# Index-helper tidying in the conv and merge stages, and one uniform head loop in the peer stage across scalar, tensor and vector engines

A Trainium2 kernel in raw Bass, reviewed for correctness before it was run.

## The reference

~~~python
import functools
import jax, jax.numpy as jnp
from jax import lax
import numpy as np
D_MODEL = 1024
BATCH = 1
SEQ = 1024
DEPTH = 1
DEC_BATCH = 8
DEC_SEQ = 4
PAST_LEN = 4096
PAGE_SIZE = 128
N_HEADS = 16
HEAD_DIM = 64
N_KV_HEADS = 4
GROUP = N_HEADS // N_KV_HEADS
WINDOW = 128
ATTN_BLOCK = 128
ROPE_THETA = 10000.0
Q_W = N_HEADS * HEAD_DIM
KV_W = N_KV_HEADS * HEAD_DIM
D_CONV = 1024
CONV_WIDTH = 3
PEER_HEADS = 8
N_KEYS = 128
N_EXPERTS = N_KEYS * N_KEYS
PEER_TOPK = 16
PEER_QDIM = 256
PEER_HALF = PEER_QDIM // 2
PEER_BLOCK = 128
IN_SIZES = (Q_W, KV_W, KV_W, D_CONV, D_CONV, D_CONV, D_MODEL, D_MODEL)
D_IN = Q_W + 2 * KV_W + 3 * D_CONV + 2 * D_MODEL
EPS = 1e-6
NEG = -1e30
kernel_name = 'hybrid_swa_shortconv_peer_adaln_step'
def rms_norm(x, g):
    xf = x.astype(jnp.float32)
    y = xf * lax.rsqrt(jnp.mean(xf * xf, axis=-1, keepdims=True) + EPS)
    return (y * g.astype(jnp.float32)).astype(x.dtype)
def rope(x, pos):
    half = HEAD_DIM // 2
    inv = jnp.power(jnp.float32(ROPE_THETA), -jnp.arange(half, dtype=jnp.float32) / half)
    ang = pos.astype(jnp.float32)[:, None] * inv[None, :]
    cos = jnp.cos(ang)[:, None, :]
    sin = jnp.sin(ang)[:, None, :]
    x1 = x[..., :half].astype(jnp.float32)
    x2 = x[..., half:].astype(jnp.float32)
    return jnp.concatenate([x1 * cos - x2 * sin, x2 * cos + x1 * sin], axis=-1).astype(x.dtype)
def in_projection(h, w_in, q_norm, k_norm, pos):
    z = h @ w_in
    parts = []
    start = 0
    for n in IN_SIZES:
        parts.append(z[..., start:start + n])
        start += n
    q, k, v, b_gate, c_gate, x_conv, g_attn, g_conv = parts
    bsz, s = h.shape[0], h.shape[1]
    q = rope(rms_norm(q.reshape(bsz, s, N_HEADS, HEAD_DIM), q_norm), pos)
    k = rope(rms_norm(k.reshape(bsz, s, N_KV_HEADS, HEAD_DIM), k_norm), pos)
    v = v.reshape(bsz, s, N_KV_HEADS, HEAD_DIM)
    u = c_gate * x_conv
    return q, k, v, u, b_gate, g_attn, g_conv
def sink_attend(q, k, v, valid, sinks):
    s = jnp.einsum('...qkgd,...skd->...kgqs', q, k).astype(jnp.float32) * (HEAD_DIM ** -0.5)
    s = jnp.where(valid, s, jnp.float32(NEG))
    sink = sinks.astype(jnp.float32).reshape(N_KV_HEADS, GROUP)[:, :, None]
    m = jnp.maximum(jnp.max(s, axis=-1), sink)
    p = jnp.exp(s - m[..., None])
    denom = jnp.sum(p, axis=-1) + jnp.exp(sink - m)
    probs = (p / denom[..., None]).astype(v.dtype)
    return jnp.einsum('...kgqs,...skd->...qkgd', probs, v)
def swa_prompt(q, k, v, sinks):
    bsz, s = q.shape[0], q.shape[1]
    nb = s // ATTN_BLOCK
    qb = q.reshape(bsz, nb, ATTN_BLOCK, N_KV_HEADS, GROUP, HEAD_DIM)
    kb = k.reshape(bsz, nb, ATTN_BLOCK, N_KV_HEADS, HEAD_DIM)
    vb = v.reshape(bsz, nb, ATTN_BLOCK, N_KV_HEADS, HEAD_DIM)
    def band(t):
        prev = jnp.concatenate([jnp.zeros_like(t[:, :1]), t[:, :-1]], axis=1)
        return jnp.concatenate([prev, t], axis=2)
    blk = jnp.arange(nb)[:, None]
    qpos = blk * ATTN_BLOCK + jnp.arange(ATTN_BLOCK)[None, :]
    kpos = (blk - 1) * ATTN_BLOCK + jnp.arange(2 * ATTN_BLOCK)[None, :]
    diff = qpos[:, :, None] - kpos[:, None, :]
    valid = (diff >= 0) & (diff <= WINDOW) & (kpos[:, None, :] >= 0)
    o = sink_attend(qb, band(kb), band(vb), valid[:, None, None], sinks)
    return o.reshape(bsz, s, Q_W)
def swa_sample(q, k, v, win_k, win_v, sinks):
    bsz, t = q.shape[0], q.shape[1]
    L = win_k.shape[1]
    ka = jnp.concatenate([win_k, k], axis=1)
    va = jnp.concatenate([win_v, v], axis=1)
    qpos = PAST_LEN + jnp.arange(t)
    kpos = PAST_LEN - L + jnp.arange(L + t)
    diff = qpos[:, None] - kpos[None, :]
    valid = (diff >= 0) & (diff <= WINDOW)
    o = sink_attend(q.reshape(bsz, t, N_KV_HEADS, GROUP, HEAD_DIM), ka, va, valid, sinks)
    return o.reshape(bsz, t, Q_W), ka[:, -L:], va[:, -L:]
def causal_conv(ext, w, t):
    y = ext[:, 0:t] * w[0]
    for j in range(1, CONV_WIDTH):
        y = y + ext[:, j:j + t] * w[j]
    return y
def peer(h, w_pq, sub_keys, u, v):
    lead = h.shape[:-1]
    tok = h.reshape(-1, D_MODEL)
    n = tok.shape[0]
    nb = -(-n // PEER_BLOCK)
    tok = jnp.pad(tok, ((0, nb * PEER_BLOCK - n), (0, 0))).reshape(nb, PEER_BLOCK, D_MODEL)
    def block(tb):
        q = (tb @ w_pq).reshape(PEER_BLOCK, PEER_HEADS, 2, PEER_HALF)
        s = jnp.einsum('thpd,hpkd->thpk', q, sub_keys)
        sv, si = lax.top_k(s, PEER_TOPK)
        cand = (sv[:, :, 0, :, None] + sv[:, :, 1, None, :]).reshape(PEER_BLOCK, PEER_HEADS, PEER_TOPK * PEER_TOPK)
        cs, ci = lax.top_k(cand, PEER_TOPK)
        i1 = jnp.take_along_axis(si[:, :, 0], ci // PEER_TOPK, axis=-1)
        i2 = jnp.take_along_axis(si[:, :, 1], ci % PEER_TOPK, axis=-1)
        e = i1 * N_KEYS + i2
        g = jax.nn.softmax(cs.astype(jnp.float32), axis=-1).astype(tb.dtype)
        ue = jnp.take(u, e, axis=0)
        a = jax.nn.gelu(jnp.einsum('td,thkd->thk', tb, ue))
        ve = jnp.take(v, e, axis=0)
        return jnp.einsum('thk,thkd->td', g * a, ve)
    out = lax.map(block, tok)
    return out.reshape(-1, D_MODEL)[:n].reshape(lead + (D_MODEL,))
def trunk_layer(x, c, pos, win_k, win_v, conv_buf, w_ada, b_ada, norm1, w_in, q_norm, k_norm,
                sinks, conv_w, w_attn_o, w_conv_o, w_out, norm2, w_peer_q, sub_keys, peer_u, peer_v):
    mod = (jax.nn.silu(c) @ w_ada + b_ada)[:, None, :]
    sh1, sc1, gt1, sh2, sc2, gt2 = jnp.split(mod, 6, axis=-1)
    t = x.shape[1]
    h = rms_norm(x, norm1) * (1 + sc1) + sh1
    q, k, v, u, b_gate, g_attn, g_conv = in_projection(h, w_in, q_norm, k_norm, pos)
    if win_k is None:
        attn = swa_prompt(q, k, v, sinks)
        new_k, new_v = k[:, -WINDOW:], v[:, -WINDOW:]
        ext = jnp.pad(u, ((0, 0), (CONV_WIDTH - 1, 0), (0, 0)))
    else:
        attn, new_k, new_v = swa_sample(q, k, v, win_k, win_v, sinks)
        ext = jnp.concatenate([conv_buf, u], axis=1)
    conv_y = causal_conv(ext, conv_w, t)
    new_conv = ext[:, -(CONV_WIDTH - 1):]
    merged = jax.nn.sigmoid(g_attn) * (attn @ w_attn_o) + jax.nn.sigmoid(g_conv) * ((b_gate * conv_y) @ w_conv_o)
    x = x + gt1 * (merged @ w_out)
    h2 = rms_norm(x, norm2) * (1 + sc2) + sh2
    x = x + gt2 * peer(h2, w_peer_q, sub_keys, peer_u, peer_v)
    return x, new_k, new_v, new_conv
def setup_inputs(seed: int = 0) -> dict:
    key = jax.random.key(seed)
    ks = jax.random.split(key, 24)
    f = jnp.float32
    nrm = lambda k, shp, s: jax.random.normal(k, shp, f) * s
    return {
        'x_prompt': nrm(ks[0], (BATCH, SEQ, D_MODEL), 1.0),
        'x_sample': nrm(ks[1], (DEC_BATCH, DEC_SEQ, D_MODEL), 1.0),
        'c_prompt': nrm(ks[2], (BATCH, D_MODEL), 1.0),
        'c_sample': nrm(ks[3], (DEC_BATCH, D_MODEL), 1.0),
        'cache_win_k': nrm(ks[4], (DEPTH, DEC_BATCH, WINDOW, N_KV_HEADS, HEAD_DIM), 1.0),
        'cache_win_v': nrm(ks[5], (DEPTH, DEC_BATCH, WINDOW, N_KV_HEADS, HEAD_DIM), 1.0),
        'state_conv': nrm(ks[6], (DEPTH, DEC_BATCH, CONV_WIDTH - 1, D_CONV), 0.5),
        'w_ada': nrm(ks[7], (DEPTH, D_MODEL, 6 * D_MODEL), 0.5 * D_MODEL ** -0.5),
        'b_ada': nrm(ks[8], (DEPTH, 6 * D_MODEL), 0.01),
        'norm1': 1.0 + nrm(ks[9], (DEPTH, D_MODEL), 0.02),
        'w_in': nrm(ks[10], (DEPTH, D_MODEL, D_IN), D_MODEL ** -0.5),
        'q_norm': 1.0 + nrm(ks[11], (DEPTH, HEAD_DIM), 0.02),
        'k_norm': 1.0 + nrm(ks[12], (DEPTH, HEAD_DIM), 0.02),
        'attn_sinks': nrm(ks[13], (DEPTH, N_HEADS), 0.5),
        'conv_w': nrm(ks[14], (DEPTH, CONV_WIDTH, D_CONV), CONV_WIDTH ** -0.5),
        'w_attn_o': nrm(ks[15], (DEPTH, Q_W, D_MODEL), Q_W ** -0.5),
        'w_conv_o': nrm(ks[16], (DEPTH, D_CONV, D_MODEL), D_CONV ** -0.5),
        'w_out': nrm(ks[17], (DEPTH, D_MODEL, D_MODEL), D_MODEL ** -0.5),
        'norm2': 1.0 + nrm(ks[18], (DEPTH, D_MODEL), 0.02),
        'w_peer_q': nrm(ks[19], (DEPTH, D_MODEL, PEER_HEADS * PEER_QDIM), D_MODEL ** -0.5),
        'peer_sub_keys': nrm(ks[20], (DEPTH, PEER_HEADS, 2, N_KEYS, PEER_HALF), PEER_HALF ** -0.5),
        'peer_u': nrm(ks[21], (DEPTH, N_EXPERTS, D_MODEL), D_MODEL ** -0.5),
        'peer_v': nrm(ks[22], (DEPTH, N_EXPERTS, D_MODEL), PEER_HEADS ** -0.5),
    }
def reference(x_prompt, x_sample, c_prompt, c_sample, cache_win_k, cache_win_v, state_conv,
              w_ada, b_ada, norm1, w_in, q_norm, k_norm, attn_sinks, conv_w, w_attn_o, w_conv_o,
              w_out, norm2, w_peer_q, peer_sub_keys, peer_u, peer_v):
    pos_p = jnp.arange(x_prompt.shape[1])
    pos_s = PAST_LEN + jnp.arange(x_sample.shape[1])
    yp, ys = x_prompt, x_sample
    kp_l, vp_l, cp_l, ks_l, vs_l, cs_l = [], [], [], [], [], []
    for l in range(DEPTH):
        lw = (w_ada[l], b_ada[l], norm1[l], w_in[l], q_norm[l], k_norm[l], attn_sinks[l], conv_w[l],
              w_attn_o[l], w_conv_o[l], w_out[l], norm2[l], w_peer_q[l], peer_sub_keys[l], peer_u[l], peer_v[l])
        yp, kp, vp, cp = trunk_layer(yp, c_prompt, pos_p, None, None, None, *lw)
        ys, kss, vss, css = trunk_layer(ys, c_sample, pos_s, cache_win_k[l], cache_win_v[l], state_conv[l], *lw)
        kp_l.append(kp); vp_l.append(vp); cp_l.append(cp)
        ks_l.append(kss); vs_l.append(vss); cs_l.append(css)
    win_k_prompt = jnp.stack(kp_l)
    win_v_prompt = jnp.stack(vp_l)
    conv_prompt = jnp.stack(cp_l)
    win_k_sample = jnp.stack(ks_l)
    win_v_sample = jnp.stack(vs_l)
    conv_sample = jnp.stack(cs_l)
    return (yp, ys, win_k_prompt, win_v_prompt, conv_prompt, win_k_sample, win_v_sample, conv_sample)
_drawn_inputs = setup_inputs
def setup_inputs(seed=0):
    import zlib
    import numpy as np
    out = dict(_drawn_inputs(seed))
    spreads = {}
    factors = {'b_ada': 3.142, 'q_norm': 8.0, 'k_norm': 3.129, 'attn_sinks': 64.0, 'norm2': 6.605}
    for name, (base, spread) in spreads.items():
        noise = np.random.default_rng([zlib.crc32(name.encode()), seed]).standard_normal(out[name].shape)
        drawn = base * np.exp(spread * noise) if base else spread * noise
        out[name] = __import__('jax').numpy.asarray(drawn.astype(out[name].dtype))
    for name, factor in factors.items():
        out[name] = (out[name] * factor).astype(out[name].dtype)
    return out
~~~

## The kernel before

This version passed the check below.

Parts that the change does not touch are left out, as marked.

~~~python
from contextlib import ExitStack
import numpy as np
import concourse.bass as bass
from concourse import mybir
ALU = mybir.AluOpType
ACT = mybir.ActivationFunctionType
F32 = mybir.dt.float32
F32R = mybir.dt.float32r
U32 = mybir.dt.uint32
AX = mybir.AxisListType.X
P = 128
D = 1024
DK = D // P
SEQ = 1024
DEC_B, DEC_T = 8, 4
NS = DEC_B * DEC_T
T = SEQ + NS
NT = SEQ // P
PAST = 4096
NH, NKV, HD = 16, 4, 64
GRP = NH // NKV
NQK = NH + NKV
WIN = 128
KVW = NKV * HD
QKVW = NH * HD + 2 * KVW
QKW = NQK * HD
CB = T // 3
PH, TOPK, NKEYS, PHALF = 8, 16, 128, 128
EPS = 1e-6
SCALE = HD ** -0.5
NEG = -1e30
GELU_A, GELU_B = 0.7978845608028654, 0.044715
NMOD = 12
RING = 8
BATCH = 4
SLOTS = PH * TOPK
# ... lines 37 to 59 left out
class Memory:
    def __init__(self, nc, ctx):
        self.nc, self.ctx = nc, ctx
    def sb(self, name, shape, dt=F32):
        return self.ctx.enter_context(self.nc.sbuf_tensor(name, shape, dt))
    def ps(self, name, shape):
        return self.ctx.enter_context(self.nc.psum_tensor(name, shape, F32))
    def sem(self, name):
        return self.ctx.enter_context(self.nc.semaphore(name))
def mods_stage(nc, d, ident, hT, attnT):
    with ExitStack() as ctx:
        m = Memory(nc, ctx)
        NR = 1 + DEC_B
# ... lines 73 to 135 left out
def qkv_attn_stage(nc, d, ident, w_qkv, hT, attnT, qk_s, v_s):
    with ExitStack() as ctx:
# ... lines 138 to 160 left out
        S = [m.sb(f"S{b}", [P, GRP, 2 * P]) for b in range(2)]
        PT = m.sb("PT", [P, GRP, 2, P])
# ... lines 163 to 189 left out
        UT = 9
        LAST = NT - 1
# ... lines 192 to 249 left out
        def _(act):
            act.wait_ge(consts, 3)
            def square_x(i, rows):
                act.wait_ge(x_loaded, 16 * (i + 1))
                if later(i):
                    act.wait_ge(psT_full, use_h(i - 1))
                nc.scalar.activation(h[0:rows, :], x[0:rows, :], ACT.Square, accum_out=ss[0:rows, :]).then_inc(x_squared, 1)
            def move_T(dst, src, use):
                act.wait_ge(psT_full, use)
# ... lines 259 to 275 left out
            def exp_group(i, g):
                act.wait_ge(max_ready, NKV * i + g + 1)
                for j in range(GRP):
                    hd = g * GRP + j
                    nc.scalar.activation(S[g % 2][:, j, :], S[g % 2][:, j, :], ACT.Exp, bias=nm[:, hd:hd + 1],
                                         accum_out=rsum[:, hd:hd + 1]).then_inc(exps, 1)
                nc.scalar.activation(es[:, g * GRP:(g + 1) * GRP], ds_[:, g * GRP:(g + 1) * GRP], ACT.Exp).then_inc(exps, 1)
            for i in range(2):
                square_x(i, P)
# ... lines 285 to 316 left out
        def _(pool):
# ... lines 318 to 328 left out
            def copy_hT(i, rows):
                hold(pool, psT_free, use_h(i))
                cols = slice(SEQ, T) if rows == NS else tile_cols(i)
                nc.gpsimd.tensor_copy(hT[:, :, cols], hTc[:, :, 0:rows]).then_inc(hT_copied, 1)
            def head_rms_of(i, rows):
                hold(pool, qk_summed, i + 1)
# ... lines 335 to 372 left out
        def _(dve):
# ... lines 374 to 383 left out
            def sum_squares(i, rows):
                r = slice(0, rows)
                dve.wait_ge(qk_squared, i + 1)
                if later(i):
                    dve.wait_ge(head_rms, i)
                nc.vector.tensor_reduce(ssh[r, :], heads(sq, r), AX, ALU.add).then_inc(qk_summed, 1)
            def norm_heads(i, rows):
                r = slice(0, rows)
                dve.wait_ge(head_rms, i + 1)
                dve.wait_ge(qk_summed, i + 1)
                nc.vector.tensor_tensor(heads(sq, r), heads(qkv, r), bc(rsh[r, :].unsqueeze(2), [rows, NQK, HD]), ALU.mult).then_inc(qkv_read, 1)
                dve.wait_ge(qkv_read, i + 1)
                nc.vector.tensor_tensor(sq[r, :], sq[r, :], gain[r, :], ALU.mult).then_inc(gained, 1)
# ... lines 397 to 458 left out
        def _(pe):
            pe.wait_ge(d["ident_loaded"], 16)
            pe.wait_ge(consts, 3)
            def turn(srcs, use, width=P, rows=P):
                if not (isinstance(use, int) and use == 1):
                    hold(pe, psT_free, use - 1)
# ... lines 465 to 547 left out
def sample_stage(nc, d, ident, qk_s, v_s, attnT, w, hT, h_hi, h_lo):
    R = GRP * DEC_T
    KN = WIN + DEC_T
    with ExitStack() as ctx:
# ... lines 552 to 560 left out
        S = m.sb("S_s", [R, DEC_B, NKV, KN])
        mx, ds_, es, den, rden = (m.sb(n, [R, DEC_B, NKV]) for n in ("mx_s", "ds_s", "es_s", "den_s", "rden_s"))
        PT = [m.sb(f"PT_s{b}", [P, NKV, R]) for b in range(2)]
        PN = [m.sb(f"PN_s{b}", [DEC_T, NKV, R]) for b in range(2)]
# ... lines 565 to 599 left out
        def _(act):
            def exps(b):
                act.wait_ge(shifted, 2 * (b + 1))
                nc.scalar.activation(S[:, b], S[:, b], ACT.Exp).then_inc(exped, 1)
                nc.scalar.activation(es[:, b], ds_[:, b], ACT.Exp).then_inc(exped, 1)
            act.wait_ge(q_turned, 1)
            for g in range(NKV):
                nc.scalar.activation(qT[:, :, g, :, :].rearrange("p b h t -> p h b t"),
                                     psA[0:HD, g * GRP:(g + 1) * GRP, :].rearrange("p h (b t) -> p h b t", t=DEC_T), ACT.Copy).then_inc(q_moved, 1)
            act.wait_ge(kn_turned, 1)
            nc.scalar.activation(kn[:], psK[0:HD, :, 0:NS], ACT.Copy).then_inc(k_moved, 1)
# ... lines 611 to 660 left out
        def _(pe):
            for n in range(NH):
                mm = nc.tensor.transpose(psA[0:HD, n, :], qk_s[:, n * HD:(n + 1) * HD], ident[0:NS, 0:NS])
            mm.then_inc(q_turned, 1)
            for n in range(NKV):
                mm = nc.tensor.transpose(psK[0:HD, n, 0:NS], qk_s[:, (NH + n) * HD:(NH + n + 1) * HD], ident[0:NS, 0:NS])
            mm.then_inc(kn_turned, 1)
            pe.wait_ge(cache_loaded, 64)
            pe.wait_ge(q_moved, NKV)
            for b in range(DEC_B):
                pe.wait_ge(k_moved, b + 1)
# ... lines 672 to 698 left out
class Weights:
# ... lines 700 to 707 left out
    def load(self, sp, n, q):
        if not (isinstance(n, int) and n < 2):
            sp.wait_ge(self.lo_ready, n - 1)
        sp.dma_start(self.raw[q][:], self.dram[n]).then_inc(self.loaded[q], 16)
    def split_hi(self, nc, act, n, q, turn):
        act.wait_ge(self.loaded[q], 16 * (turn + 1))
        if not (isinstance(n, int) and n < 2):
            act.wait_ge(self.block_done, 3 * (n - 1))
        nc.scalar.activation(self.hi[q][:], self.raw[q][:], ACT.Copy).then_inc(self.hi_ready, 1)
    def split_lo(self, nc, dve, n, q):
        dve.wait_ge(self.hi_ready, n + 1)
        nc.vector.tensor_tensor(self.lo[q][:], self.raw[q][:], self.hi[q][:].bitcast(F32), ALU.subtract).then_inc(self.lo_ready, 1)
    def multiply(self, nc, out, q, hi, lo, cols):
        passes = [(self.hi[q], hi), (self.hi[q], lo), (self.lo[q], hi)]
        for k in range(DK):
            for n, (w, x) in enumerate(passes):
                mm = nc.tensor.matmul(out, w[:, k, :], x[:, k, cols], start=(k == 0 and n == 0), stop=(k == DK - 1 and n == 2))
        mm.then_inc(self.block_done, 1)
def pairs(eng, body, chunks=DK):
    for b in range(2):
        body(b, b, 0)
# ... lines 729 to 733 left out
BLOCK_COLS = [slice(j * CB, (j + 1) * CB) for j in range(3)]
CONV_PARTS = 5
MERGE_PARTS = 2
CONV_UNITS = CONV_PARTS * DK
def conv_stage(nc, d, h_hi, h_lo, yT, w):
    with ExitStack() as ctx:
# ... lines 740 to 747 left out
        new = m.sb("conv_new", [P, DK, 2 + 2 * DEC_B])
        banks = [m.ps(f"conv_bank{j}", [P, 512]) for j in range(6)]
        s = m.sem
        small_loaded, zeroed = s("small_loaded"), s("zeroed")
        c_moved, u_ready = s("c_moved"), s("u_ready")
        gate_done, gate_stored = s("gate_done"), [s(f"gate_stored{g}") for g in range(2)]
        conv_step, y_ready, state_placed, tail_saved, tail_stored = s("conv_step"), s("y_ready"), s("state_placed"), s("tail_saved"), s("tail_stored")
        block = ctx.enter_context(nc.Block())
        TAIL = SEQ - 2 * CB
        def unit(c, b, i, p):
            m_ = CONV_PARTS * b + p
            return CONV_PARTS * c + p, m_ % 2, CONV_PARTS * i + m_ // 2
        def done(c, p, j):
            return 3 * (CONV_PARTS * c + p) + j + 1
        def bank(b, p, j):
            return banks[(3 * (CONV_PARTS * b + p) + j) % 6]
        @block.sync
        def _(sp):
            for dst, name in ((cw, "conv_wT"), (state, "stateT")):
                sp.dma_start(dst[:], d[name]).then_inc(small_loaded, 16)
            def chunk(c, b, i):
                for p in range(CONV_PARTS):
                    n, q, _ = unit(c, b, i, p)
                    w.load(sp, n + 2, q)
                    if p >= 3:
                        sp.wait_ge(gate_done, 6 * c + 3 * (p - 2))
                        sp.dma_start(d["gates"][p - 3, one_of(c)].rearrange("a p n -> p (a n)"), th[p - 3][:]).then_inc(gate_stored[p - 3], 16)
            pairs(sp, chunk)
            sp.wait_ge(tail_saved, 2 * DK)
            sp.dma_start(d["conv_new"], new[:]).then_inc(tail_stored, 16)
            sp.wait_ge(tail_stored, 16)
            for g in range(2):
                sp.wait_ge(gate_stored[g], 16 * DK)
        @block.tensor
        def _(pe):
            pe.wait_ge(d["h_split"], 2)
            def chunk(c, b, i):
                first = isinstance(c, int) and c == 0
                for p in range(CONV_PARTS):
                    n, q, _ = unit(c, b, i, p)
                    pe.wait_ge(w.lo_ready, n + 1)
                    for j in range(3):
                        if p == 0 and not first:
                            pe.wait_ge(gate_done, 6 * (c - 1) + 3 + j + 1)
                        if p == 1 and not first:
                            pe.wait_ge(y_ready, 4 * (c - 1) + j + 1 + (j == 2))
                        if p == 2:
                            pe.wait_ge(c_moved, 3 * c + j + 1)
                        if p == 3:
                            pe.wait_ge(u_ready, 3 * c + j + 1)
                        if p == 4:
                            pe.wait_ge(gate_done, 6 * c + j + 1)
                        w.multiply(nc, bank(b, p, j)[:, 0:CB], q, h_hi, h_lo, BLOCK_COLS[j])
            pairs(pe, chunk)
        @block.scalar
        def _(act):
            w.split_hi(nc, act, 0, 0, 0)
            def chunk(c, b, i):
                first = isinstance(c, int) and c == 0
                for p in range(CONV_PARTS):
                    n, q, _ = unit(c, b, i, p)
                    w.split_hi(nc, act, n + 1, 1 - q, CONV_PARTS * i + (CONV_PARTS * b + p + 1) // 2)
                    if p in (2, 3) and not first:
                        act.wait_ge(gate_stored[p - 2], 16 * c)
                    for j in range(3):
                        if p == 0:
                            act.wait_ge(w.block_done, done(c, p, j))
                            if not first:
                                act.wait_ge(u_ready, 3 * c)
                            nc.scalar.activation(csb[:, BLOCK_COLS[j]], bank(b, p, j)[:, 0:CB], ACT.Copy).then_inc(c_moved, 1)
# ... lines 818 to 835 left out
        def _(dve):
            w.split_lo(nc, dve, 0, 0)
            dve.wait_ge(small_loaded, 32)
            dve.wait_ge(zeroed, 2)
            def chunk(c, b, i):
                st = Steps(dve, conv_step, base=7 * c)
                one = one_of(c)
                y = lambda lo, hi: yT[:, one, lo:hi].rearrange("p a n -> p (a n)")
                def split(p):
                    n, q, _ = unit(c, b, i, p)
                    w.split_lo(nc, dve, n + 1, 1 - q)
                split(0)
                split(1)
                if not (isinstance(c, int) and c < 2):
                    dve.wait_ge(tail_saved, 2 * (c - 1))
                for j in range(3):
                    dve.wait_ge(c_moved, 3 * c + j + 1)
                    dve.wait_ge(w.block_done, done(c, 1, j))
                    cg, xp = csb[:, BLOCK_COLS[j]], bank(b, 1, j)
# ... lines 855 to 876 left out
                for j in range(3):
                    dve.wait_ge(w.block_done, done(c, 4, j))
                    width = CB if j < 2 else TAIL
                    cols = (j * CB, j * CB + width)
                    nc.vector.tensor_tensor(y(*cols), y(*cols), bank(b, 4, j)[:, 0:width], ALU.mult).then_inc(y_ready, 1)
                nc.vector.tensor_tensor(y(SEQ, T), ys[:].rearrange("p b t -> p (b t)"), bank(b, 4, 2)[:, TAIL:CB], ALU.mult).then_inc(y_ready, 1)
            pairs(dve, chunk)
def merge_stage(nc, d, full, hi, lo, w, w_out):
    with ExitStack() as ctx:
# ... lines 886 to 897 left out
        def _(sp):
            for g in range(2):
                sp.dma_start(th[g][:], d["gates"][g, 0]).then_inc(gate_loaded[g], 16)
            def chunk(c, b, i, last=False):
                for p in range(MERGE_PARTS):
                    if not last:
# ... lines 904 to 929 left out
                        else:
                            pe.wait_ge(gated[p], 3 * (c - 1) + j + 1)
                        w.multiply(nc, banks[p][j][:, 0:CB], p, hi[p], lo[p], BLOCK_COLS[j])
            pairs(pe, chunk)
        @block.scalar
        def _(act):
            def split(p):
                for j in range(3):
                    nc.scalar.activation(hi[p][:, :, BLOCK_COLS[j]], full[p][:, :, BLOCK_COLS[j]], ACT.Copy).then_inc(src_hi[p], 1)
            def turn(c, i, p):
                n = CONV_UNITS + 2 * c + p + 1
                w.split_hi(nc, act, n, 1 - p, (CONV_UNITS // 2) + c + p)
            split(0)
            turn(0, 0, 0)
            split(1)
            turn(0, 0, 1)
            with act.Fori(1, DK - 1) as c:
                turn(c, c, 0)
                turn(c, c, 1)
            turn(DK - 1, 0, 0)
        @block.vector
        def _(dve):
            def split(p):
                for j in range(3):
                    dve.wait_ge(src_hi[p], j + 1)
                    cols = BLOCK_COLS[j]
                    nc.vector.tensor_tensor(lo[p][:, :, cols], full[p][:, :, cols], hi[p][:, :, cols].bitcast(F32), ALU.subtract).then_inc(src_lo[p], 1)
            def chunk(c, b, i, first=False, last=False):
                if first:
                    split(0)
# ... lines 960 to 965 left out
                for j in range(3):
                    cols = BLOCK_COLS[j]
                    dve.wait_ge(w.block_done, done(c, 0, j))
                    nc.vector.scalar_tensor_tensor(out[b][:, cols], th[0][:, cols], 1.0, banks[0][j][:, 0:CB], ALU.add, ALU.mult).then_inc(gated[0], 1)
                if not last:
                    w.split_lo(nc, dve, CONV_UNITS + 2 * c + 2, 0)
                dve.wait_ge(gate_loaded[1], 16 * (c + 1))
                for j in range(3):
                    cols = BLOCK_COLS[j]
                    dve.wait_ge(w.block_done, done(c, 1, j))
                    nc.vector.scalar_tensor_tensor(th[1][:, cols], th[1][:, cols], 1.0, banks[1][j][:, 0:CB], ALU.add, ALU.mult).then_inc(gated[1], 1)
                    dve.wait_ge(gated[1], 3 * c + j + 1)
                    nc.vector.tensor_tensor(out[b][:, cols], out[b][:, cols], th[1][:, cols], ALU.add).then_inc(merged, 1)
            chunk(0, 0, 0, first=True)
            chunk(1, 1, 0)
# ... lines 981 to 984 left out
            chunk(DK - 1, 1, DK // 2 - 1, last=True)
def residual_stage(nc, d, ident, w, w_pq):
    with ExitStack() as ctx:
        m = Memory(nc, ctx)
# ... lines 989 to 1006 left out
        block = ctx.enter_context(nc.Block())
        def tiles(eng, body):
            for b in range(2):
                body(b, b, P, 0)
# ... lines 1011 to 1016 left out
        def _(sp):
            def load(i, b, rows):
                if not early(i, 2):
                    sp.wait_ge(y_mult, i - 1)
                cols = slice(SEQ, T) if rows == NS else tile_cols(i)
                sp.dma_start(mT[b][:, :, 0:rows], d["mergedT"][:, :, cols]).then_inc(mT_loaded[b], 16)
                if not early(i, 2):
                    sp.wait_ge(x1_ready, i - 1)
                sp.dma_start(x[b][0:rows, :], d["x"][tile_rows(i, rows), :]).then_inc(in_loaded[b], 16)
            def store(i, b, rows):
# ... lines 1027 to 1030 left out
                dst = d["h2T"][one, :, :].rearrange("a p (k n) -> p (a k) n", n=P)
                sp.dma_start(dst[:, :, 0:rows], h2T[b][:, :, 0:rows]).then_inc(out_stored[b], 16)
            load(0, 0, P)
            load(1, 1, P)
# ... lines 1035 to 1052 left out
        def _(pe):
            pe.wait_ge(d["w_out_loaded"], 16)
            pe.wait_ge(half_set, 1)
            def mult(i, b, rows, k):
# ... lines 1057 to 1063 left out
                mm.then_inc(y_mult, 1)
            def turn(i, b, rows):
                pe.wait_ge(h2_ready, i + 1)
                if not early(i, 1):
# ... lines 1068 to 1083 left out
        def _(act):
            def body(i, b, rows, k):
                act.wait_ge(x1_ready, i + 1)
                nc.scalar.activation(h2[b][0:rows, :], x1[b][0:rows, :], ACT.Square, accum_out=ss[0:rows, :]).then_inc(x1_squared, 1)
                act.wait_ge(turned, i + 1)
                nc.scalar.activation(h2T[b][:, :, 0:rows], psT[:, :, 0:rows], ACT.Copy).then_inc(h2T_ready, 1)
            for b in range(2):
                body(b, b, P, 0)
# ... lines 1092 to 1129 left out
def peer_stage(nc, d, ident, w):
    with ExitStack() as ctx:
# ... lines 1132 to 1169 left out
        q_mult, q_moved, q_turned, qT_moved, key_mult, keys_moved = s("q_mult"), s("q_moved3"), s("q_turned3"), s("qT_moved"), s("key_mult"), s("keys_moved")
        top_step, pick_step, softmax_in, exp_done, ids_ready, gates_ready = s("top_step"), s("pick_step"), s("softmax_in"), s("exp_done"), s("ids_ready"), s("gates_ready")
        staged, slot_free, dotted, gelu_step, gelu_in, tanh_done, coef_ready, diag_ready = s("staged"), s("slot_free"), s("dotted"), s("gelu_step"), s("gelu_in"), s("tanh_done"), s("coef_ready"), s("diag_ready")
        gathered = [s(f"gathered{r}") for r in range(RING)]
        folded = s("folded")
        h2_taken, y_step, y_ready = s("h2_taken"), s("y_step"), s("y_ready")
        block = ctx.enter_context(nc.Block())
        NB = TOPK // BATCH
        FOLDS = P // NS
        def heads(eng, unit, t, rows, next_rows):
            loops = PH // 2 - (next_rows == NS)
            with eng.Fori(0, loops) as hp:
                for b in range(2):
                    unit(PH * t + 2 * hp + b, 2 * hp + b, b, rows, next_rows, False)
            for h in range(2 * loops, PH):
                unit(PH * t + h, h, h % 2, rows, next_rows, False)
        def picks_first(h, next_rows):
            return next_rows == NS and isinstance(h, int) and h == PH - 1
        def schedule(eng, unit, begin=None, end=None):
            def tile(t, rows, next_rows):
                if begin and rows:
                    begin(t, rows)
                heads(eng, unit, t, rows, next_rows)
                if end and rows:
                    end(t, rows)
            tile(-1, None, P)
            with eng.Fori(0, NT - 1) as t:
                tile(t, P, P)
            tile(NT - 1, P, NS)
            if begin:
                begin(NT, P)
            for b in range(2):
# ... lines 1202 to 1205 left out
        def _(sp):
            sp.dma_start(h2T[:], d["h2T"][0].rearrange("p (k n) -> p k n", n=P)).then_inc(h2T_loaded, 16)
            sp.dma_start(fold[:], d["fold"]).then_inc(small_loaded, 16)
            sp.dma_start(iota[:], d["iota"].partition_broadcast(P)).then_inc(small_loaded, 16)
            sp.dma_start(keys[:], d["subkT"]).then_inc(small_loaded, 16)
            sp.dma_start(h2n[:], d["h2"][0:P, :]).then_inc(h2_loaded, 16)
            sp.dma_start(x1[:], d["x1"][0:P, :]).then_inc(x1_loaded, 16)
            sp.dma_start(gt2[:], d["modrows"][0:1, 5 * D:6 * D].partition_broadcast(P).rearrange("p a n -> p (a n)")).then_inc(gt2_loaded, 16)
            sp.wait_ge(q_mult, PH)
            sp.dma_start(h2T[:], d["h2T"][1].rearrange("p (k n) -> p k n", n=P)).then_inc(h2T_loaded, 16)
            def tile(t, next_rows, rows_after):
                sp.wait_ge(h2_taken, t + 1)
                for f in range(1 if next_rows == P else FOLDS):
                    sp.dma_start(h2n[f * NS:f * NS + next_rows, :], d["h2"][tile_rows(t + 1, next_rows), :]).then_inc(h2_loaded, 16)
                if rows_after:
                    sp.wait_ge(q_mult, PH * (t + 2))
                    one = slice(t + 2, t + 3) if isinstance(t, int) else bass.ds(t + 2, 1)
                    src = d["h2T"][one, :, :].rearrange("a p (k n) -> p (a k) n", n=P)
                    sp.dma_start(h2T[:, :, 0:rows_after], src[:, :, 0:rows_after]).then_inc(h2T_loaded, 16)
                if next_rows == NS:
                    sp.wait_ge(ids_ready, PH * (NT + 1))
                    sp.wait_ge(gates_ready, PH * (NT + 1))
                    for f in range(FOLDS):
                        for dst, src in ((ids_s, ids), (gates_s, gates)):
                            sp.dma_start(dst[f * NS:(f + 1) * NS, :, :], src[0:NS, 2 * f:2 * f + 2, :]).then_inc(folded, 16)
                sp.wait_ge(y_ready, t + 1)
                sp.dma_start(d["y"][tile_rows(t, P), :], y[:]).then_inc(y_stored, 16)
                sp.dma_start(x1[0:next_rows, :], d["x1"][tile_rows(t + 1, next_rows), :]).then_inc(x1_loaded, 16)
            with sp.Fori(0, NT - 2) as t:
                tile(t, P, P)
# ... lines 1236 to 1244 left out
        def _(pool):
            nc.gpsimd.memset(zeros[:], 0.0).then_inc(zero_set, 1)
            def unit(n, h, b, last):
                if last:
                    hold(pool, folded, 32 * FOLDS)
# ... lines 1250 to 1255 left out
                for j in range(TOPK):
                    hold(pool, slot_free, TOPK * n + j + 1)
                    nc.gpsimd.indirect_dma_start(ring[j % RING][:], None, d["uv"],
                                                 bass.IndirectOffsetOnAxis(ap=idx[b][:, j:j + 1], axis=0)).then_inc(gathered[j % RING], 16)
            with pool.Fori(0, NT) as t:
                with pool.Fori(0, PH // 2) as hp:
# ... lines 1262 to 1266 left out
        def _(act):
# ... lines 1268 to 1271 left out
            def weigh(n, q, last):
                bq = q % 2
                act.wait_ge(gelu_in, NB * n + q + 1)
                nc.scalar.activation(th[bq][:], g1[bq][:], ACT.Tanh, scale=GELU_A).then_inc(tanh_done, 1)
                act.wait_ge(coef_ready, NB * n + q + 1)
                for k in range(BATCH):
                    r = (q * BATCH + k) % RING
                    nc.scalar.activation(diag[r][:, 0:NS] if last else diag[r][:], fold[:] if last else ident[:], ACT.Copy, scale=co[bq][:, k:k + 1]).then_inc(diag_ready, 1)
            def unit(n, h, b, rows, next_rows, last):
                m_ = n + PH
                ahead = picks_first(h, next_rows)
                def move(dst, src, full, sem):
                    act.wait_ge(full, m_ + 1)
                    nc.scalar.activation(dst, src, ACT.Copy).then_inc(sem, 1)
                def pick_step(q):
                    r = slice(0, next_rows)
                    if q == 0:
                        move(q_sb[r, :], psq[r, :], q_mult, q_moved)
                    elif q == 1:
                        move(qT[:, :, r], psT[:, :, r], q_turned, qT_moved)
                    elif q == 2:
                        move(sc[r], pss[r], key_mult, keys_moved)
                    else:
                        act.wait_ge(softmax_in, m_ + 1)
                        nc.scalar.activation(ex[r, :], cs[r, :], ACT.Exp, bias=nmax[r, :], accum_out=esum[r, :]).then_inc(exp_done, 1)
                if ahead:
                    for q in range(NB):
                        pick_step(q)
                for q in range(NB):
                    if rows:
                        weigh(n, q, last)
                    if next_rows and not ahead:
                        pick_step(q)
            schedule(act, unit)
        @block.tensor
        def _(pe):
            pe.wait_ge(w_loaded, 16)
            pe.wait_ge(small_loaded, 48)
            pe.wait_ge(zero_set, 1)
            def begin(t, rows):
                pe.wait_ge(y_step, t + 1)
                for c in range(2):
                    nc.tensor.matmul(acc[:, c * 512:(c + 1) * 512], zeros[:, 0:P], zeros[:], start=True, stop=False, skip_group_check=True)
            def unit(n, h, b, rows, next_rows, last):
                m_ = n + PH
                cols = bass.ds(h * 2 * PHALF, 2 * PHALF)
                ahead = picks_first(h, next_rows)
                def pick_step(q):
                    r = slice(0, next_rows)
                    if q == 0:
                        for k in range(DK):
                            mm = nc.tensor.matmul(psq[r, :], h2T[:, k, r], w[:, k, cols], start=(k == 0), stop=(k == DK - 1))
                        mm.then_inc(q_mult, 1)
                    elif q == 1:
                        hold(pe, q_moved, m_ + 1)
                        for p in range(2):
                            mm = nc.tensor.transpose(psT[:, p, r], q_sb[r, p * P:(p + 1) * P], ident[r, r])
                        mm.then_inc(q_turned, 1)
                    elif q == 2:
                        pe.wait_ge(qT_moved, m_ + 1)
                        for p in range(2):
                            one = bass.ds(2 * h + p, 1)
                            mm = nc.tensor.matmul(pss[r, p, :], qT[:, p, r], keys[:, one, :].rearrange("p a n -> p (a n)"), start=True, stop=True)
                        mm.then_inc(key_mult, 1)
                if ahead:
                    for q in range(NB):
                        pick_step(q)
                for q in range(NB):
                    if next_rows and not ahead:
                        pick_step(q)
                    if rows:
                        for k in range(BATCH):
                            j = q * BATCH + k
                            hold(pe, diag_ready, TOPK * n + j + 1)
                            for c in range(2):
                                out = slice(0, NS if last else P)
                                mm = nc.tensor.matmul(acc[out, c * 512:(c + 1) * 512], diag[j % RING][:, out],
                                                      ring[j % RING][:, D + c * 512:D + (c + 1) * 512], start=False, stop=False, skip_group_check=True)
                            mm.then_inc(slot_free, 1)
            def tile(t, rows, next_rows):
                if next_rows:
                    pe.wait_ge(h2T_loaded, 16 * (t + 2))
                if rows:
                    begin(t, rows)
                heads(pe, unit, t, rows, next_rows)
            tile(-1, None, P)
            with pe.Fori(0, NT - 1) as t:
                tile(t, P, P)
            tile(NT - 1, P, NS)
            begin(NT, P)
            for b in range(2):
                unit(PH * NT + b, b, b, P, None, True)
        @block.vector
        def _(dve):
            dve.wait_ge(small_loaded, 48)
            dve.sem_inc(y_step, 1)
            SMALL = 3
            TOP = 19
            def begin(t, rows):
                dve.wait_ge(h2_loaded, 16 * (NT + FOLDS) if isinstance(t, int) and t == NT else 16 * (t + 1))
                dve.wait_ge(dotted, 2 * TOPK + SLOTS * t)
                nc.vector.tensor_copy(h2c[0:rows, :], h2n[0:rows, :]).then_inc(h2_taken, 1)
                hold(dve, h2_taken, t + 1)
            def end(t, rows):
# ... lines 1376 to 1382 left out
                nc.vector.tensor_tensor(y[r, :], y[r, :], x1[r, :], ALU.add).then_inc(y_ready, 1)
            def dots(n, b, q, rows):
                r, bq = slice(0, rows), q % 2
                st = Steps(dve, gelu_step, base=(SMALL * NB + 1) * n + 1 + SMALL * q)
# ... lines 1387 to 1396 left out
                nc.vector.tensor_tensor(g1[bq][r, :], g1[bq][r, :], a[bq][r, :], ALU.mult).then_inc(gelu_in, 1)
                dve.wait_ge(tanh_done, NB * n + q + 1)
                st.did(nc.vector.scalar_tensor_tensor(co[bq][r, :], th[bq][r, :], 1.0, a[bq][r, :], ALU.add, ALU.mult))
                st.wait()
                nc.vector.tensor_tensor(co[bq][r, :], co[bq][r, :], gcur[b][r, q * BATCH:(q + 1) * BATCH], ALU.mult).then_inc(coef_ready, 1)
            def choose(m_, rows):
                r = slice(0, rows)
                st = Steps(dve, top_step, base=TOP * m_, own=True)
# ... lines 1405 to 1429 left out
                st.wait()
                nc.vector.tensor_scalar(nmax[r, :], cs[r, 0:1], -1.0, None, ALU.mult).then_inc(softmax_in, 1)
                st.did(nc.vector.max_index(ci[r, E8[1]], cs[r, E8[1]], cand2[r, :]))
                st.wait()
                st.did(nc.vector.tensor_scalar(pair[r, 0, :], ci[r, :], 4, None, ALU.logical_shift_right))
                st.did(nc.vector.tensor_scalar(pair[r, 1, :], ci[r, :], TOPK - 1, None, ALU.bitwise_and))
                assert st.n == TOP, st.n
            def choose_ids(m_, h, rows, staged_before):
                r = slice(0, rows)
                one = bass.ds(h, 1)
                st = Steps(dve, pick_step, base=4 * m_)
                dve.wait_ge(top_step, TOP * (m_ + 1))
                halves = pair[r].rearrange("p a k -> p (a k)")
                st.did(nc.vector.tensor_tensor(pick[r].rearrange("p a k j -> p (a k) j"), bc(halves.unsqueeze(2), [rows, 2 * TOPK, TOPK]),
# ... lines 1444 to 1449 left out
                if staged_before:
                    dve.wait_ge(staged, m_ - PH + 1)
                nc.vector.scalar_tensor_tensor(ids[r, one, :].rearrange("p a k -> p (a k)"), picked[r, 0, :], float(NKEYS), picked[r, 1, :],
                                               ALU.mult, ALU.add).then_inc(ids_ready, 1)
                dve.wait_ge(exp_done, m_ + 1)
                st.did(nc.vector.reciprocal(rsum[r, :], esum[r, :]))
                st.wait()
                nc.vector.tensor_scalar(gates[r, one, :].rearrange("p a k -> p (a k)"), ex[r, :], rsum[r, :], 0.5, ALU.mult, ALU.mult).then_inc(gates_ready, 1)
            def unit(n, h, b, rows, next_rows, last):
                m_ = n + PH
                if rows:
                    if last:
                        dve.wait_ge(folded, 32 * FOLDS)
                    else:
                        dve.wait_ge(gates_ready, n + 1)
                    src = gates_s[:, h:h + 1, :] if last else gates[:, bass.ds(h, 1), :]
                    g = Steps(dve, gelu_step, base=(SMALL * NB + 1) * n)
                    g.did(nc.vector.tensor_copy(gcur[b][:], src.rearrange("p a k -> p (a k)")))
                    g.wait()
                def pick():
                    choose(m_, next_rows)
                    choose_ids(m_, h, next_rows, rows is not None)
                if picks_first(h, next_rows):
                    pick()
                if rows:
                    for q in range(NB):
                        dots(n, b, q, rows)
                if next_rows and not picks_first(h, next_rows):
                    pick()
            schedule(dve, unit, begin, end)
def build(nc, ins, outs):
    d = dict(ins)
    d.update(outs)
    def scratch(name, shape):
        return nc.dram_tensor(name, shape, F32, kind="Internal").ap()
    d["modrows"] = scratch("modrows", (1 + DEC_B, NMOD * 512))
    d["x1"] = scratch("x1_d", (T, D))
    d["h2"] = scratch("h2_d", (T, D))
# ... lines 1488 to 1490 left out
    with ExitStack() as whole:
        def sb(ctx, name, shape):
            return ctx.enter_context(nc.sbuf_tensor(name, shape, F32))
        def sem(name):
            return whole.enter_context(nc.semaphore(name))
# ... lines 1496 to 1504 left out
        with ExitStack() as c2:
# ... lines 1506 to 1510 left out
            with ExitStack() as c3:
                spare_at = nc.sbuf_base
                hi_part = c3.enter_context(nc.sbuf_tensor("hi_part", [P, DK, T], F32R))[:]
# ... lines 1514 to 1516 left out
                with ExitStack() as c4:
                    w = Weights(d, lambda name, shape, dt: c4.enter_context(nc.sbuf_tensor(name, shape, dt)), sem)
# ... lines 1519 to 1526 left out
def _constants():
    half = HD // 2
    inv = (10000.0 ** (-np.arange(half, dtype=np.float32) / np.float32(half)).astype(np.float64)).astype(np.float32)
    pos = np.concatenate([np.arange(SEQ), np.tile(PAST + np.arange(DEC_T), DEC_B)]).astype(np.float32)
# ... lines 1531 to 1535 left out
    tok, j = np.tile(np.arange(DEC_T), GRP)[:, None], np.arange(WIN + DEC_T)[None, :]
    mask_s = np.where((j >= tok) & (j <= tok + WIN), 0.0, NEG).astype(np.float32)
    return dict(ident=np.eye(P, dtype=np.float32), cos=np.concatenate([cos, cos], 1), sin=np.concatenate([-sin, sin], 1),
                mask=masks, mask_s=mask_s, fold=np.tile(np.eye(NS, dtype=np.float32), (P // NS, 1)), iota=np.arange(TOPK, dtype=np.float32))
# ... lines 1540 to 1543 left out
def _layout(a):
# ... lines 1545 to 1549 left out
    return dict(
# ... lines 1551 to 1556 left out
        gain=np.concatenate([np.tile(a["q_norm"][0], NH), np.tile(a["k_norm"][0], NKV)]),
# ... lines 1558 to 1569 left out
_OUTS = dict(y=(T, D), win_k_p=(P, KVW), win_v_p=(P, KVW), win_k_s=(DEC_B, WIN, KVW), win_v_s=(DEC_B, WIN, KVW),
             conv_new=(P, DK, 2 + 2 * DEC_B))
def kernel(**inputs):
# ... lines 1573 to 1577 left out
    ins = {n: nc.dram_tensor(f"in_{n}", v.shape, F32, kind="ExternalInput").ap() for n, v in arrays.items()}
    outs = {n: nc.dram_tensor(f"out_{n}", shape, F32, kind="ExternalOutput").ap() for n, shape in _OUTS.items()}
# ... lines 1580 to 1591 left out
~~~

## The change

The change removes special cases and unused arguments. The conv stage's `unit` returns only the weight number and buffer parity, and the merge stage's scalar helper loses an unused index and gets a clearer name. In the peer stage every tile now runs its eight heads in one `Fori(0, PH // 2)` loop. The last head before the sample tokens picks its experts at the same point as every other head, so `heads`, `picks_first` and the `ahead` branches go away.

~~~diff
--- before.py
+++ after.py
@@ -753,11 +753,10 @@
         gate_done, gate_stored = s("gate_done"), [s(f"gate_stored{g}") for g in range(2)]
         conv_step, y_ready, state_placed, tail_saved, tail_stored = s("conv_step"), s("y_ready"), s("state_placed"), s("tail_saved"), s("tail_stored")
         block = ctx.enter_context(nc.Block())
         TAIL = SEQ - 2 * CB
-        def unit(c, b, i, p):
-            m_ = CONV_PARTS * b + p
-            return CONV_PARTS * c + p, m_ % 2, CONV_PARTS * i + m_ // 2
+        def unit(c, b, p):
+            return CONV_PARTS * c + p, (CONV_PARTS * b + p) % 2
         def done(c, p, j):
             return 3 * (CONV_PARTS * c + p) + j + 1
         def bank(b, p, j):
             return banks[(3 * (CONV_PARTS * b + p) + j) % 6]
@@ -766,9 +765,9 @@
             for dst, name in ((cw, "conv_wT"), (state, "stateT")):
                 sp.dma_start(dst[:], d[name]).then_inc(small_loaded, 16)
             def chunk(c, b, i):
                 for p in range(CONV_PARTS):
-                    n, q, _ = unit(c, b, i, p)
+                    n, q = unit(c, b, p)
                     w.load(sp, n + 2, q)
                     if p >= 3:
                         sp.wait_ge(gate_done, 6 * c + 3 * (p - 2))
                         sp.dma_start(d["gates"][p - 3, one_of(c)].rearrange("a p n -> p (a n)"), th[p - 3][:]).then_inc(gate_stored[p - 3], 16)
@@ -783,9 +782,9 @@
             pe.wait_ge(d["h_split"], 2)
             def chunk(c, b, i):
                 first = isinstance(c, int) and c == 0
                 for p in range(CONV_PARTS):
-                    n, q, _ = unit(c, b, i, p)
+                    n, q = unit(c, b, p)
                     pe.wait_ge(w.lo_ready, n + 1)
                     for j in range(3):
                         if p == 0 and not first:
                             pe.wait_ge(gate_done, 6 * (c - 1) + 3 + j + 1)
@@ -804,9 +803,9 @@
             w.split_hi(nc, act, 0, 0, 0)
             def chunk(c, b, i):
                 first = isinstance(c, int) and c == 0
                 for p in range(CONV_PARTS):
-                    n, q, _ = unit(c, b, i, p)
+                    n, q = unit(c, b, p)
                     w.split_hi(nc, act, n + 1, 1 - q, CONV_PARTS * i + (CONV_PARTS * b + p + 1) // 2)
                     if p in (2, 3) and not first:
                         act.wait_ge(gate_stored[p - 2], 16 * c)
                     for j in range(3):
@@ -841,9 +840,9 @@
                 st = Steps(dve, conv_step, base=7 * c)
                 one = one_of(c)
                 y = lambda lo, hi: yT[:, one, lo:hi].rearrange("p a n -> p (a n)")
                 def split(p):
-                    n, q, _ = unit(c, b, i, p)
+                    n, q = unit(c, b, p)
                     w.split_lo(nc, dve, n + 1, 1 - q)
                 split(0)
                 split(1)
                 if not (isinstance(c, int) and c < 2):
@@ -935,19 +934,19 @@
         def _(act):
             def split(p):
                 for j in range(3):
                     nc.scalar.activation(hi[p][:, :, BLOCK_COLS[j]], full[p][:, :, BLOCK_COLS[j]], ACT.Copy).then_inc(src_hi[p], 1)
-            def turn(c, i, p):
+            def split_next(c, p):
                 n = CONV_UNITS + 2 * c + p + 1
                 w.split_hi(nc, act, n, 1 - p, (CONV_UNITS // 2) + c + p)
             split(0)
-            turn(0, 0, 0)
+            split_next(0, 0)
             split(1)
-            turn(0, 0, 1)
+            split_next(0, 1)
             with act.Fori(1, DK - 1) as c:
-                turn(c, c, 0)
-                turn(c, c, 1)
-            turn(DK - 1, 0, 0)
+                split_next(c, 0)
+                split_next(c, 1)
+            split_next(DK - 1, 0)
         @block.vector
         def _(dve):
             def split(p):
                 for j in range(3):
@@ -1175,22 +1174,15 @@
         h2_taken, y_step, y_ready = s("h2_taken"), s("y_step"), s("y_ready")
         block = ctx.enter_context(nc.Block())
         NB = TOPK // BATCH
         FOLDS = P // NS
-        def heads(eng, unit, t, rows, next_rows):
-            loops = PH // 2 - (next_rows == NS)
-            with eng.Fori(0, loops) as hp:
-                for b in range(2):
-                    unit(PH * t + 2 * hp + b, 2 * hp + b, b, rows, next_rows, False)
-            for h in range(2 * loops, PH):
-                unit(PH * t + h, h, h % 2, rows, next_rows, False)
-        def picks_first(h, next_rows):
-            return next_rows == NS and isinstance(h, int) and h == PH - 1
         def schedule(eng, unit, begin=None, end=None):
             def tile(t, rows, next_rows):
                 if begin and rows:
                     begin(t, rows)
-                heads(eng, unit, t, rows, next_rows)
+                with eng.Fori(0, PH // 2) as hp:
+                    for b in range(2):
+                        unit(PH * t + 2 * hp + b, 2 * hp + b, b, rows, next_rows, False)
                 if end and rows:
                     end(t, rows)
             tile(-1, None, P)
             with eng.Fori(0, NT - 1) as t:
@@ -1278,31 +1270,25 @@
                     r = (q * BATCH + k) % RING
                     nc.scalar.activation(diag[r][:, 0:NS] if last else diag[r][:], fold[:] if last else ident[:], ACT.Copy, scale=co[bq][:, k:k + 1]).then_inc(diag_ready, 1)
             def unit(n, h, b, rows, next_rows, last):
                 m_ = n + PH
-                ahead = picks_first(h, next_rows)
                 def move(dst, src, full, sem):
                     act.wait_ge(full, m_ + 1)
                     nc.scalar.activation(dst, src, ACT.Copy).then_inc(sem, 1)
-                def pick_step(q):
-                    r = slice(0, next_rows)
-                    if q == 0:
-                        move(q_sb[r, :], psq[r, :], q_mult, q_moved)
-                    elif q == 1:
-                        move(qT[:, :, r], psT[:, :, r], q_turned, qT_moved)
-                    elif q == 2:
-                        move(sc[r], pss[r], key_mult, keys_moved)
-                    else:
-                        act.wait_ge(softmax_in, m_ + 1)
-                        nc.scalar.activation(ex[r, :], cs[r, :], ACT.Exp, bias=nmax[r, :], accum_out=esum[r, :]).then_inc(exp_done, 1)
-                if ahead:
-                    for q in range(NB):
-                        pick_step(q)
                 for q in range(NB):
                     if rows:
                         weigh(n, q, last)
-                    if next_rows and not ahead:
-                        pick_step(q)
+                    if next_rows:
+                        r = slice(0, next_rows)
+                        if q == 0:
+                            move(q_sb[r, :], psq[r, :], q_mult, q_moved)
+                        elif q == 1:
+                            move(qT[:, :, r], psT[:, :, r], q_turned, qT_moved)
+                        elif q == 2:
+                            move(sc[r], pss[r], key_mult, keys_moved)
+                        else:
+                            act.wait_ge(softmax_in, m_ + 1)
+                            nc.scalar.activation(ex[r, :], cs[r, :], ACT.Exp, bias=nmax[r, :], accum_out=esum[r, :]).then_inc(exp_done, 1)
             schedule(act, unit)
         @block.tensor
         def _(pe):
             pe.wait_ge(w_loaded, 16)
@@ -1314,32 +1300,26 @@
                     nc.tensor.matmul(acc[:, c * 512:(c + 1) * 512], zeros[:, 0:P], zeros[:], start=True, stop=False, skip_group_check=True)
             def unit(n, h, b, rows, next_rows, last):
                 m_ = n + PH
                 cols = bass.ds(h * 2 * PHALF, 2 * PHALF)
-                ahead = picks_first(h, next_rows)
-                def pick_step(q):
-                    r = slice(0, next_rows)
-                    if q == 0:
-                        for k in range(DK):
-                            mm = nc.tensor.matmul(psq[r, :], h2T[:, k, r], w[:, k, cols], start=(k == 0), stop=(k == DK - 1))
-                        mm.then_inc(q_mult, 1)
-                    elif q == 1:
-                        hold(pe, q_moved, m_ + 1)
-                        for p in range(2):
-                            mm = nc.tensor.transpose(psT[:, p, r], q_sb[r, p * P:(p + 1) * P], ident[r, r])
-                        mm.then_inc(q_turned, 1)
-                    elif q == 2:
-                        pe.wait_ge(qT_moved, m_ + 1)
-                        for p in range(2):
-                            one = bass.ds(2 * h + p, 1)
-                            mm = nc.tensor.matmul(pss[r, p, :], qT[:, p, r], keys[:, one, :].rearrange("p a n -> p (a n)"), start=True, stop=True)
-                        mm.then_inc(key_mult, 1)
-                if ahead:
-                    for q in range(NB):
-                        pick_step(q)
                 for q in range(NB):
-                    if next_rows and not ahead:
-                        pick_step(q)
+                    if next_rows:
+                        r = slice(0, next_rows)
+                        if q == 0:
+                            for k in range(DK):
+                                mm = nc.tensor.matmul(psq[r, :], h2T[:, k, r], w[:, k, cols], start=(k == 0), stop=(k == DK - 1))
+                            mm.then_inc(q_mult, 1)
+                        elif q == 1:
+                            hold(pe, q_moved, m_ + 1)
+                            for p in range(2):
+                                mm = nc.tensor.transpose(psT[:, p, r], q_sb[r, p * P:(p + 1) * P], ident[r, r])
+                            mm.then_inc(q_turned, 1)
+                        elif q == 2:
+                            pe.wait_ge(qT_moved, m_ + 1)
+                            for p in range(2):
+                                one = bass.ds(2 * h + p, 1)
+                                mm = nc.tensor.matmul(pss[r, p, :], qT[:, p, r], keys[:, one, :].rearrange("p a n -> p (a n)"), start=True, stop=True)
+                            mm.then_inc(key_mult, 1)
                     if rows:
                         for k in range(BATCH):
                             j = q * BATCH + k
                             hold(pe, diag_ready, TOPK * n + j + 1)
@@ -1352,9 +1332,11 @@
                 if next_rows:
                     pe.wait_ge(h2T_loaded, 16 * (t + 2))
                 if rows:
                     begin(t, rows)
-                heads(pe, unit, t, rows, next_rows)
+                with pe.Fori(0, PH // 2) as hp:
+                    for b in range(2):
+                        unit(PH * t + 2 * hp + b, 2 * hp + b, b, rows, next_rows, False)
             tile(-1, None, P)
             with pe.Fori(0, NT - 1) as t:
                 tile(t, P, P)
             tile(NT - 1, P, NS)
@@ -1465,18 +1447,13 @@
                     src = gates_s[:, h:h + 1, :] if last else gates[:, bass.ds(h, 1), :]
                     g = Steps(dve, gelu_step, base=(SMALL * NB + 1) * n)
                     g.did(nc.vector.tensor_copy(gcur[b][:], src.rearrange("p a k -> p (a k)")))
                     g.wait()
-                def pick():
+                    for q in range(NB):
+                        dots(n, b, q, rows)
+                if next_rows:
                     choose(m_, next_rows)
                     choose_ids(m_, h, next_rows, rows is not None)
-                if picks_first(h, next_rows):
-                    pick()
-                if rows:
-                    for q in range(NB):
-                        dots(n, b, q, rows)
-                if next_rows and not picks_first(h, next_rows):
-                    pick()
             schedule(dve, unit, begin, end)
 def build(nc, ins, outs):
     d = dict(ins)
     d.update(outs)
~~~

## The check

The check is the build for the chip, then a run in the instruction-level simulator with its race detector on. The run must end, and the outputs must be finite and agree with the reference within bounds. The ways it can end:

A. it passes
B. a data race: two accesses to the same memory (SBUF, PSUM or DRAM) that nothing orders, a PSUM bank conflict among them
C. a semaphore race: a wait that different increments can meet, or an increment or clear that is not ordered with a wait and can change what the wait sees
D. deadlock or hang: instructions wait on each other for ever, whether the build finds the cycle, the simulator stops, or the run times out
E. NaN or inf turns up in an output or on the way
F. wrong values: finite, but they differ from the reference by more than the check allows
G. a read of memory that was never written or still holds another tile's data, or an access out of bounds
H. the build refuses the kernel: no space, an operand or instruction that the hardware rules do not allow, or a check of the builder such as low-precision accumulation
I. the chip stops the program with an error

## The review, before the run

**Reordered head, main risk.** Only one unit changes order: t = NT-1 = 7, h = 7, so n = 63 and m_ = 71, with `next_rows` = NS. Its picks ran before its dots and are now interleaved. Heads 0 to 6 of the same tile already ran the interleaved order with 32 rows.

**Deadlock in that unit.** The waits form this chain:
- PE step 0 raises `q_mult` to 72.
- ACT runs `weigh(63, 0)`, then moves `q_sb` and raises `q_moved` to 72.
- PE step 1 holds on `q_moved` and turns q. ACT moves `qT` after `weigh(63, 1)`.
- PE step 2 waits on `qT_moved`. ACT moves `sc` after `weigh(63, 2)`.
- ACT runs `weigh(63, 3)`, then waits `softmax_in` 72.

DVE runs all four `dots` first, and `dots(63, 3)` needs `tanh_done` from `weigh(63, 3)`. ACT reaches that before it waits for `softmax_in`. DVE then runs `choose`, ACT runs Exp, and `choose_ids` gets `exp_done`. There is no cycle.

**Fold to the sample units.** SP waits `ids_ready` and `gates_ready` for `PH * (NT + 1)` = 72. Both get one increment per pick, m_ = 0 to 71, whatever the order. SP's earlier wait in that tile, `h2_taken` >= 8, is met by DVE's `begin(7)` before the heads. SP then issues 4 x 2 DMAs, so `folded` reaches 128 = `32 * FOLDS`. Pool and DVE need that only for n = 64 and 65. Pool's gathers for n = 63 do not depend on it, so the dots that now precede the pick can finish. The fold starts later, which costs time only.

**`end(NT-1)` and `begin(NT)`.** SP waits for the fold's inputs before `y_ready` 8. DVE finishes the pick before `end(7)`, so program order agrees. The x1 rows for tile 7 are loaded at the end of SP's `tile(6)`, with no dependence on the fold. PE's `begin(NT)` waits `y_step` 9, as before.

**Overwrites of `gates` and `ids`.** Pick m_ = 71 writes `gates[:, 7]`, which n = 63 reads. That read is the `gcur[b]` copy followed by `g.wait()`, still ahead of the pick. `ids[:, 7]` is guarded by `dve.wait_ge(staged, m_ - PH + 1)`, which is 64; Pool stages n = 63 before its gathers. No later pick overwrites either buffer while the fold reads it.

**Single buffers (`q_sb`, `qT`, `sc`, `ex`, `esum`).** ACT waits `softmax_in` at the end of each unit, so `sc` has been consumed before its next write. `ex` and `esum` are read by DVE before its next `softmax_in`. This is the order of all other heads.

**PSUM.** `psq`, `psT` and `pss` keep their producer and consumer waits. `acc` is still cleared only after `y_step`. The rearrangement brings no new pair of engines to a bank.

**Step counters.** `gelu_step` is based on n, while `top_step` and `pick_step` are based on m_. They are separate semaphores with fixed counts per unit, so swapping picks and dots leaves every base right.

**Loop coverage.** Previously there were 3 trips of two heads plus heads 6 and 7 unrolled. Now 4 trips of two give `2 * hp + b` = 0 to 7. Parity b equals h % 2 either way. Slices such as `bass.ds(h, 1)` with a register h were already built for 32 rows. PE's own `tile` received the same loop.

**Inlined bodies.** `r`, `one`, `k` and `mm` are assigned before use. In DVE, `dots` sits under `if rows` and the pick under `if next_rows`. The tile of t = -1 and the last units therefore do what they did.

**Conv.** n = 5c + p and q = (5b + p) % 2 are unchanged. ACT computes its load turn explicitly and never used the third value. All four visible callers are updated; a call in an omitted line would fail at build, but none is likely there.

**Merge.** `turn` never used i. All five calls became `split_next` with the same n, buffer and turn. Numerics and dtypes are untouched.

**Least trusted place.** The handover from unit n = 63 through SP's fold to n = 64. The counts above close it.

Chances: A 95%, B 1%, C 0.5%, D 1.5%, E 0.3%, F 0.5%, G 0.4%, H 0.6%, I 0.2%.

Forecast: A

## The result

The version passed the check.

## Why

**What the run decides.** The run ended, the race detector raised nothing, and the outputs agreed with the reference. The version before the change also passed. Which line carries the order at each place is reasoning from the code; no variant with a line removed was run.

**Three engines moved together.** Only head 7 of tile 7 changes order: n = 63, m_ = 71. In the old code ACT, PE and DVE all did that pick ahead of the dots. All three now use the order that the other heads already used.
- DVE runs `dots` for four batches and then `choose`. In batch 0 it waits `tanh_done` for 4 · 63 + 1 = 253.
- ACT runs `weigh(63, 0)` first and reaches `act.wait_ge(softmax_in, m_ + 1)`, value 72, only after `weigh(63, 3)`.

Had ACT alone kept the early pick, it would wait for `q_turned` 72 before `weigh(63, 0)`. PE raises that in its pick step 1, behind its batch 0 matmuls, which hold on `diag_ready` 1009 and up, and those increments come from `weigh(63, 0)`. Each would wait for the other. Had DVE alone kept it, its pick would need, ahead of `dots`, the scores `sc` that ACT moves after `weigh(63, 2)`, while ACT waited `gelu_in` 253 in `weigh(63, 0)`. Both are deadlocks by count; not run.

**The ring.** Gathers use `ring[j % RING]` with eight slots, so `dots(63, 2)` and `dots(63, 3)` need slots last used by j = 0 to 3 and j = 4 to 7 of the same head. PE frees the second group after its pick step 1, which holds on `q_moved` 72. ACT raises that right after `weigh(63, 0)`, which needs only the first four gathers. The chain closes without a cycle.

**Data of the current head.** `gcur[b]` is filled from `gates` and followed by `g.wait()` before the pick writes the same head's column. On `ids`, `dve.wait_ge(staged, m_ - PH + 1)` waits for 64, the staging of n = 63. A pick put ahead of the `gcur` copy would have given unit n = 63 the sample rows' gates in its first 32 rows.

**The fold.** SP waits `ids_ready` and `gates_ready` for 8 · 9 = 72. Picks run for m_ = 0 to 71, one increment each. Eight DMAs then bring `folded` to 128 = `32 * FOLDS`. Doing pick 71 later changes when 72 arrives, not whether. A fold waiting for 64 could have copied stale columns.

**Loads around it.** `h2_loaded` gets 1 + 7 + 4 = 12 DMAs, which equals `NT + FOLDS` in `begin`.

**Loops and helpers.** Four trips of two heads give h = 0 to 7, with b equal to h % 2. Three trips in the last of these tiles would have left two picks out, and SP would wait for 72 for ever. In the conv stage `n` and `q` keep their formulas. ACT's load turn was already written out as `CONV_PARTS * i + (CONV_PARTS * b + p + 1) // 2`. The build succeeded, so no reached caller still unpacks three values.

**Not settled.** The bodies of `hold`, `end`, `dots`, `choose` and Pool's staging are partly or wholly left out, so their waits are inferred. The cost of starting the fold later was not measured.

## On a chip

The simulator pass does not show the numbers or the time on hardware. The later start of the fold follows from the code, but its cost on a chip is not shown by anything above.

## The review in hindsight

The review was right. The deciding step was to isolate the single unit whose order changes, n = 63 with m_ = 71, and walk it across PE, ACT and DVE. It saw that `dots(63, 3)` needs `tanh_done` from a `weigh` that ACT reaches before `softmax_in`. It then closed the fold with real counts: 72 picks and `folded` at 128.

There is one real gap. The deadlock walk left out Pool and the eight-slot ring; the fold paragraph mentions Pool's gathers but not their slots. `dots(63, 3)` also needs gathers whose slots PE frees with its batch 1 matmuls. Those come behind PE's hold on `q_moved` 72, which ACT now raises only after `weigh(63, 0)`. "There is no cycle" was therefore stated before that edge was followed. The lines `hold(pool, slot_free, TOPK * n + j + 1)` and `mm.then_inc(slot_free, 1)` show it, and following it gives the same answer.

The review could also have said outright that the old early pick was removed from PE, ACT and DVE in the same change.

## What to carry to other kernels

When work is moved earlier or later on several engines at once, list each engine's new order for the one unit that changes and walk the waits with real semaphore values, including the recycling of ring slots. Check that every engine moved: two engines left in different orders can each wait on work that the other has queued later. Where a later consumer waits for a total, count the increments over all trips, since a changed order keeps the total but a lost trip does not.
